# A change to a kernel

A Trainium2 kernel in raw Bass. Each change is traced through the code before it is run; then its result is given, and at the end why.

## The inputs

From the reference program:

~~~python
D_MODEL = 1024
BATCH = 1
SEQ = 512
DEPTH = 1
CONV_GROUPS = 8
ATTN_HEADS = 8
HEAD_DIM = D_MODEL // (CONV_GROUPS + ATTN_HEADS)
CONV_WIDTH = CONV_GROUPS * HEAD_DIM
ATTN_WIDTH = ATTN_HEADS * HEAD_DIM
MIX_WIDTH = CONV_WIDTH + ATTN_WIDTH
IN_WIDTH = 3 * CONV_WIDTH + 3 * ATTN_WIDTH
CONV_K = 3
MOBA_BLOCK = 256
MOBA_TOPK = 3
ATTN_Q_CHUNK = 64
PEER_HEADS = 8
PEER_NKEYS = 128
PEER_N_EXPERTS = PEER_NKEYS * PEER_NKEYS
PEER_DKEY = 256
PEER_TOPK = 16
PEER_TOKEN_CHUNK = 128
NORM_EPS = 1e-6
NEG_INF = -1e30
kernel_name = "hybrid_conv_moba_peer_block"
_drawn_inputs = setup_inputs
def setup_inputs(seed: int = 0) -> dict:
    key = jax.random.key(seed)
    ks = jax.random.split(key, 16)
    D = D_MODEL
    def nrm(k, shape, scale):
        return jax.random.normal(k, shape, jnp.float32) * scale
    return {
        "x": nrm(ks[0], (BATCH, SEQ, D), 1.0),
        "c": nrm(ks[1], (BATCH, D), 1.0),
        "ada_w": nrm(ks[2], (DEPTH, D, 6 * D), 0.5 * D ** -0.5),
        "ada_b": nrm(ks[3], (DEPTH, 6 * D), 0.02),
        "mix_pre_gain": 1.0 + nrm(ks[4], (DEPTH, D), 0.02),
        "mix_post_gain": 1.0 + nrm(ks[5], (DEPTH, D), 0.02),
        "w_in": nrm(ks[6], (DEPTH, D, IN_WIDTH), D ** -0.5),
        "conv_w": nrm(ks[7], (DEPTH, CONV_K, CONV_WIDTH), CONV_K ** -0.5),
        "group_gain": 1.0 + nrm(ks[8], (DEPTH, MIX_WIDTH), 0.02),
        "w_out": nrm(ks[9], (DEPTH, MIX_WIDTH, D), MIX_WIDTH ** -0.5),
        "ffn_pre_gain": 1.0 + nrm(ks[10], (DEPTH, D), 0.02),
        "ffn_post_gain": 1.0 + nrm(ks[11], (DEPTH, D), 0.02),
        "peer_wq": nrm(ks[12], (DEPTH, D, PEER_HEADS * PEER_DKEY), D ** -0.5),
        "peer_keys": nrm(ks[13], (DEPTH, PEER_HEADS, 2, PEER_NKEYS, PEER_DKEY // 2), (PEER_DKEY // 2) ** -0.5),
        "peer_u": nrm(ks[14], (DEPTH, PEER_N_EXPERTS, D), D ** -0.5),
        "peer_v": nrm(ks[15], (DEPTH, PEER_N_EXPERTS, D), D ** -0.5),
    }
def setup_inputs(seed=0):
    import zlib
    import numpy as np
    out = dict(_drawn_inputs(seed))
    spreads = {}
    factors = {}
    for name, (base, spread) in spreads.items():
        noise = np.random.default_rng([zlib.crc32(name.encode()), seed]).standard_normal(out[name].shape)
        drawn = base * np.exp(spread * noise) if base else spread * noise
        out[name] = __import__('jax').numpy.asarray(drawn.astype(out[name].dtype))
    for name, factor in factors.items():
        out[name] = (out[name] * factor).astype(out[name].dtype)
    return out
~~~

## The kernel

This version passes the check below. Parts that the changes do not touch are left out, as marked.

~~~python
from contextlib import ExitStack
import numpy as np
import concourse.bass as bass
from concourse import mybir
from concourse.alu_op_type import AluOpType as ALU
ACT = mybir.ActivationFunctionType
F32 = mybir.dt.float32
F16 = mybir.dt.float16
BF16 = mybir.dt.bfloat16
U32 = mybir.dt.uint32
AX = mybir.AxisListType
P = 128
D = 1024
T = 512
KC = D // P
TT = T // P
HD = 64
NCONV = 4
NHEAD = 8
PH = 8
NK = 128
# ... lines 22 to 25 left out
W_SCALE = 256.0
# ... lines 27 to 36 stand in the diff
for _j in range(4):
    PAIRS += [("wout", 2 * _j), ("ada", 40 + 2 * _j)]
# ... lines 39 to 41 left out
SLOTS = 4
RING = 4
# ... lines 44 to 55 left out
GBLK = 64
NV_S0 = SPLIT0["v"]
class Chain:
    def __init__(self, eng, sem):
        self.eng, self.sem, self.base, self.n = eng, sem, 0, 0
    def link(self, ins):
        self.n += 1
        ins.then_inc(self.sem, 1)
        self.eng.wait_ge(self.sem, self.base + self.n)
    def enter(self, it, steps):
        self.start, self.base, self.n = self.n, it * steps + self.n, 0
# ... lines 67 to 73 stand in the diff
        def sb(name, shape, dt=F32):
            return ctx.enter_context(nc.sbuf_tensor(name, shape, dt))
        def sem(name):
            return ctx.enter_context(nc.semaphore(name))
        bank = [ctx.enter_context(nc.psum_tensor(f"bank{b}", [P, 512], F32)) for b in range(8)]
# ... lines 79 to 81 left out
        x_sb = sb("x_sb", [P, KC, T])
        act_hi = sb("act_hi", [P, KC, T], F16)
        act_lo = sb("act_lo", [P, KC, T], F16)
        y_sb = sb("y_sb", [P, KC, T])
        big = sb("big", [P, 16384])
        par_sb = sb("par_sb", [P, NPAR])
# ... lines 88 to 94 stand in the diff
        ones = sb("ones", [P, P])
        group_ones = sb("group_ones", [P, P])
# ... lines 97 to 99 left out
        iota_f = sb("iota_f", [P, P], F16)
# ... lines 101 to 106 stand in the diff
            v_ = big[:, at:at + n]
            names = " ".join(f"a{j}" for j in range(len(shape)))
# ... lines 109 to 120 stand in the diff
        assert at <= 16384
        gate_buf, _ = carve(0, (2, NK, GBLK))
        at = 0
        a_in, at = carve(at, (4, T))
        g_in, at = carve(at, (4, T))
        wgt, at = carve(at, (2, T))
        wgt_hi = big[:, at:at + 4 * T // 2].bitcast(F16).rearrange("p (r t) -> p r t", r=4)
# ... lines 128 to 135 stand in the diff
        top_v = sb("top_v", [P, TT, K16])
# ... lines 137 to 158 left out
        s_par = sem("params_in")
        s_x = sem("x_in")
        s_keys = sem("keys_in")
        s_stage = [sem(f"stage_in{j}") for j in range(SLOTS)]
        s_const = sem("consts_ready")
        s_hi = sem("hi_ready")
# ... lines 165 to 183 stand in the diff
        s_nmax = sem("negmax_ready")
        s_exp = sem("exp_ready")
        s_norm = sem("probs_ready")
        s_ptr = sem("probs_transposed")
# ... lines 188 to 197 stand in the diff
        s_rank = sem("rank_ready")
# ... lines 199 to 208 left out
        s_oha = [sem(f"oh_a_ready{j}") for j in range(2)]
        s_gb = [sem(f"gate_bank_ready{j}") for j in range(2)]
        s_gev = [sem(f"gates_evacuated{j}") for j in range(2)]
# ... lines 212 to 216 left out
        s_whi = sem("weighted_hi_ready")
# ... lines 218 to 225 stand in the diff
        s_apart = sem("waits_apart")
        PRIMED = 1
        block = ctx.enter_context(nc.Block())
        def apart(eng):
            eng.sem_inc(s_apart, 1)
        def landed(eng, kind, i):
            p = PAIR_AT[(kind, i - i % 2)]
            eng.wait_ge(s_stage[p % SLOTS], 16 * (p // SLOTS + 1))
            return stage[:, p % SLOTS, i % 2, :]
        def landed8(eng, pair0, it, j):
            eng.wait_ge(s_stage[j // 2 % SLOTS], it * 16 + 16 * (pair0 // SLOTS + j // 8 + 1))
            return stage[:, j // 2 % SLOTS, j % 2, :]
# ... lines 238 to 243 stand in the diff
                sp.dma_start(stage[:, slot, :, :], chunks.rearrange("n p f -> p n f")).then_inc(s_stage[slot], 16)
            def freed(p):
                kind, i = PAIRS[p]
                if kind == "ada":
                    sp.wait_ge(s_ada, ADA_SEEN[p])
                else:
                    sp.wait_ge(s_lo, SPLIT0[kind] + i + 2)
# ... lines 251 to 263 stand in the diff
            for s in range(SLOTS):
# ... lines 265 to 301 left out
            def v_group(it, last):
                for half in range(2):
# ... lines 304 to 306 left out
                    if not (last and half):
                        for j in range(4):
                            sp.wait_ge(s_w32, it * 8 + 4 * half + j + 1)
# ... lines 310 to 312 left out
            with sp.Fori(0, NE // 8 - 1) as it:
# ... lines 314 to 320 stand in the diff
        def _(pool):
# ... lines 322 to 336 left out
                              allow_small_or_imprecise_dtypes=True))
# ... lines 338 to 350 stand in the diff
                    pool.wait_ge(s_rank, it * 2 + r + 1)
# ... lines 352 to 357 left out
            with pool.Fori(0, GCH // 2) as it:
                for r in range(2):
# ... lines 360 to 365 left out
                    for t in range(GTOK):
# ... lines 367 to 372 stand in the diff
            def hi(s, piece):
                act.activation(w_hi[:, s % RING, :, :].rearrange("p a b -> p (a b)"), piece, ACT.Copy,
                               scale=W_SCALE).then_inc(s_hi, 1)
            def hi_at(s):
                if s < SPLIT0["wq"]:
                    kind = "win" if s < SPLIT0["wout"] else "wout"
                    piece = landed(act, kind, s - SPLIT0[kind])
                else:
                    piece = landed8(act, WQ_PAIR0, 0, s - SPLIT0["wq"])
# ... lines 382 to 416 stand in the diff
                if i < 4:
                    ins = act.activation(qT[:, i, :], src, ACT.Copy, scale=UNSCALE * HD ** -0.5)
                elif i < 8:
                    ins = act.activation(kT[:, i - 4, :], src, ACT.Copy, scale=UNSCALE)
                else:
                    if i >= 10:
                        act.wait_ge(s_vtr, i - 9)
# ... lines 424 to 430 stand in the diff
# ... lines 431 to 433 left out
                    act.activation(probs[:, b, 0:w], bank[2 + b][:, 0:w], ACT.Exp, bias=negmax[:, b:b + 1],
                                   accum_out=psum_row[:, b:b + 1]).then_inc(s_exp, 1)
                if 1 <= k <= UNITS:
# ... lines 437 to 439 left out
# ... lines 440 to 477 stand in the diff
                    act.wait_ge(s_ps[j % 2], it * 4 + j // 2 + PRIMED)
                    act.activation(pq[:, j % 2, :], bank[j % 2][:, :], ACT.Copy, scale=UNSCALE
                                   ).then_inc(s_evac[j % 2], 1)
# ... lines 481 to 529 left out
            with act.Fori(0, NE // 8 - 1) as it:
# ... lines 531 to 545 stand in the diff
            def lo(s, ring, piece):
# ... lines 547 to 550 left out
            def lo_at(s):
                if s < SPLIT0["wq"]:
                    kind = "win" if s < SPLIT0["wout"] else "wout"
                    piece = landed(dve, kind, s - SPLIT0[kind])
# ... lines 555 to 595 stand in the diff
# ... lines 596 to 598 left out
# ... lines 599 to 605 stand in the diff
                    dve.wait_ge(s_score, n + 1)
                    if n >= 2:
# ... lines 608 to 622 stand in the diff
                        ch.link(dve.tensor_scalar(y_sb[:, j, :], conv_in[:, j, 0:T], tap[0], None, ALU.mult))
                        for t in (1, 2):
# ... lines 625 to 631 stand in the diff
                    lo_at(i + RING)
                if k < UNITS:
# ... lines 634 to 636 left out
# ... lines 637 to 677 stand in the diff
                    ins = dve.max(vals[q][:, 0:8], srcs[q])
# ... lines 679 to 746 left out
            for j in range(8):
                if j == 1:
# ... lines 749 to 751 left out
                    dve.scalar_tensor_tensor(out=sv, in0=sv, scalar=G_SCALE,
# ... lines 753 to 759 stand in the diff
                    ch.link(dve.tensor_copy(gateT[:, :], bank[4][:, :]))
                    ch.link(dve.tensor_copy(gate16[:, :], gateT[:, :]))
                    dve.tensor_copy(idxT[:, 2, :], gate16[:, :])
                    dve.tensor_tensor(idxT[:, 3, :], gateT[:, :], gate16[:, :], ALU.subtract).then_inc(s_idx, 1)
# ... lines 764 to 795 left out
            with dve.Fori(0, NE // 8 - 1) as it:
# ... lines 797 to 856 stand in the diff
                    pe.wait_ge(s_vtok, j - 1)
                for kt in range(TT):
                    ins = pe.transpose(bank[4 + j % 2][:, P * kt:P * kt + P], vT[:, j % 2, P * kt:P * kt + P],
# ... lines 860 to 871 stand in the diff
# ... lines 872 to 887 left out
            def values(n):
# ... lines 889 to 891 left out
                if n % 8 == 0 and n:
                    pe.wait_ge(s_ya, n // 8)
                for kt in range(qt + 1):
# ... lines 895 to 905 stand in the diff
# ... lines 906 to 908 left out
                if 1 <= k <= UNITS:
# ... lines 910 to 936 stand in the diff
            def peer_scores(it, j):
                pe.wait_ge(s_evac[j % 2], it * 4 + 16 + j // 2 + 1)
                pe.wait_ge(s_psr[j % 2], it * 4 + j // 2 + PRIMED)
                for tt in range(TT):
                    ins = pe.matmul(bank[2 + j % 2][:, NK * tt:NK * tt + NK], pq[:, j % 2, P * tt:P * tt + P],
# ... lines 942 to 953 stand in the diff
# ... lines 954 to 959 left out
            with pe.Fori(0, UNITS // 8) as it:
                for j in range(8):
# ... lines 962 to 968 stand in the diff
                        for tt in range(TT):
                            ins = pe.transpose(bank[2 + q][:, P * tt:P * tt + P], src[:, P * tt:P * tt + P],
                                               ident[:, :])
                    ins.then_inc(s_gtr, 1)
# ... lines 973 to 1022 left out
def tiles(w):
    k, n = w.shape
    return np.ascontiguousarray(w.reshape(k // P, P, n // P, P).transpose(2, 1, 0, 3)).reshape(n // P, P, k)
def columns(vec):
    return vec.reshape(-1, P).T
def kernel(**inputs):
    import concourse.bacc as bacc
    from concourse.bass_utils import run_bass_kernel_spmd as run
    i = {k: np.asarray(a) for k, a in inputs.items()}
# ... lines 1032 to 1043 stand in the diff
        "u": np.ascontiguousarray(i["peer_u"][0].reshape(NE, P, KC, P).transpose(0, 3, 2, 1)).reshape(NE, P, D),
# ... lines 1045 to 1054 left out
~~~

## The check

Each version is built for the chip and then run in the instruction-level simulator with its race detector on. The run must end, and the outputs must be finite and agree with the reference within bounds. A version can fail by a data race, a semaphore race, a deadlock, NaN or inf, wrong values, a read of memory that it has not written, or a refusal by the build. The simulator fills memory that was never written with NaN and refuses most reads of bytes that still belong to an earlier tile.

## Change 1, to the kernel above

~~~diff
--- before.py
+++ after.py
@@ -27,10 +27,13 @@
 G_SCALE = 64.0
 UNSCALE = 1.0 / W_SCALE
 Y_UNSCALE = 1.0 / (W_SCALE * G_SCALE)
-PG1, PG1P, PGG, PG2, PG2P, PC_, PB, PCW = 0, 8, 16, 24, 32, 40, 48, 96
-NPAR = 96 + 3 * NCONV
+PG1, PG1P, PGG, PG2, PG2P, PB, PCW = 0, 8, 16, 24, 32, 40, 88
+NPAR = 88 + 3 * NCONV
 SH1, SC1, GT1, SH2, SC2, GT2 = (8 * j for j in range(6))
-WIN_ORDER = list(range(12, 24)) + list(range(4, 12)) + list(range(0, 4))
+WIN_ORDER = list(range(12, 24)) + [t for j in range(NCONV) for t in (4 + j, 8 + j, j)]
+NORM_ORDER = (0, 4, 1, 5, 6, 2, 7, 3)
+NORM_STEP = (9, 11, 18, 20, 26, 28, 34, 36)
+STEPS = 40
 PAIRS = [("ada", 2 * j) for j in range(8)]
 for _j in range(12):
     PAIRS += [("win", 2 * _j), ("ada", 16 + 2 * _j)]
@@ -67,7 +70,7 @@
     def leave(self, steps, times):
         assert self.n == steps, (self.n, steps)
         self.base, self.n = 0, self.start + steps * times
-def build(nc, xT, par, ada, win, wout, wq, keys, u, v, out):
+def build(nc, xT, c_row, par, ada, win, wout, wq, keys, u, v, out):
     a_dram = nc.dram_tensor("act_spill", (NE, P, T), F32, kind="Internal").ap()
     g_dram = nc.dram_tensor("gate_spill", (T // GBLK, P, NK, GBLK), F32, kind="Internal").ap()
     with ExitStack() as ctx:
@@ -88,7 +91,6 @@
         mod = sb("mod", [P, 48])
         amul = sb("amul", [P, 2, KC])
         gmul = sb("gmul", [P, 2, KC])
-        silu_c = sb("silu_c", [P, KC])
         norm_tmp = sb("norm_tmp", [P, 6, T])
         rstd, sq, tmp = (norm_tmp[:, 2 * j:2 * j + 2, :] for j in range(3))
         a_out = norm_tmp[:, 2:6, :]
@@ -101,6 +103,7 @@
         iota16 = sb("iota16", [P, K16])
         eps_sb = sb("eps_sb", [P, 1])
         keys_sb = sb("keys_sb", [P, 2 * PH, NK])
+        silu_c = keys_sb[:, 0:KC, :].rearrange("p h n -> p (h n)")
         pq = sb("pq", [P, 2, T])
         def carve(at, shape):
             n = int(np.prod(shape))
@@ -109,12 +112,14 @@
             if len(shape) > 1:
                 v_ = v_.rearrange(f"p ({names}) -> p {names}", **{f"a{j}": s for j, s in enumerate(shape)})
             return v_, at + n
+        x_rstd, _ = carve(0, (KC, T))
+        mix_out, _ = carve(0, (KC, T))
         at = 0
         qT, at = carve(at, (4, T))
         kT, at = carve(at, (4, T))
         vT, at = carve(at, (2, T))
         v_tok, at = carve(at, (TT, 512))
-        gcT, at = carve(at, (4, T))
+        gcT, at = carve(at, (2, T))
         conv_in, at = carve(at, (4, T + 2))
         probs, at = carve(at, (2, T))
         probsT, at = carve(at, (2, T))
@@ -128,8 +133,11 @@
         at += 4 * T // 2
         wgt_lo = big[:, at:at + 4 * T // 2].bitcast(F16).rearrange("p (r t) -> p r t", r=4)
         at += 4 * T // 2
+        y_first = norm_tmp[:, 0, :]
         y_f, at = carve(at, (KC, T))
         assert at <= 16384
+        y16 = y_sb[:, :, :].rearrange("p a b -> p (a b)").bitcast(F16).rearrange("p (a b) -> p a b", a=KC)
+        y_hi, y_lo = y16[:, :, 0:T], y16[:, :, T:2 * T]
         negmax = sb("negmax", [P, 2])
         psum_row = sb("psum_row", [P, 2])
         rrow = sb("rrow", [P, 2])
@@ -165,19 +173,19 @@
         s_lo = sem("lo_ready")
         s_tile = sem("tile_done")
         s_evac = [sem(f"tile_evacuated{j}") for j in range(2)]
+        s_c = sem("c_in")
         s_silu = sem("silu_ready")
-        s_ada = sem("ada_used")
+        s_ada = sem("mod_column_ready")
         s_mod = sem("mod_ready")
         s_sq = sem("squares_ready")
         s_stat = sem("squares_summed")
-        s_root = sem("root_ready")
+        s_log = sem("log_ready")
         s_rstd = sem("rstd_ready")
         s_rused = sem("rstd_used")
         s_xr = sem("x_rstd_ready")
         s_act32 = sem("act32_ready")
         s_acthi = sem("act_hi_ready")
         s_actlo = sem("act_lo_ready")
-        s_qk = sem("qkv_ready")
         s_vtr = sem("v_transposed")
         s_vtok = sem("v_tok_ready")
         s_score = sem("scores_ready")
@@ -188,10 +196,8 @@
         s_pT = sem("probsT_ready")
         s_pv = sem("pv_done")
         s_ya = sem("attn_out_ready")
-        s_yc = sem("conv_out_ready")
-        s_gc = sem("gc_ready")
-        s_yw = sem("mixer_out_ready")
-        s_x1 = sem("x1_ready")
+        s_res = sem("mixer_residual_ready")
+        s_x1 = [sem(f"x1_ready{j}") for j in range(2)]
         s_pq = sem("peer_q_ready")
         s_ps = [sem(f"peer_scores_ready{j}") for j in range(2)]
         s_psr = [sem(f"peer_scores_read{j}") for j in range(2)]
@@ -218,8 +224,8 @@
         s_wlo = sem("weighted_lo_ready")
         s_ysum = sem("y_summed")
         s_fin0 = sem("y_first_evacuated")
-        s_fin = sem("y_odd_evacuated")
-        s_fin2 = sem("out_ready")
+        s_fres = sem("final_residual_ready")
+        s_fin2 = [sem(f"out_ready{j}") for j in range(2)]
         s_out = sem("out_stored")
         s_dve = sem("dve_chain")
         s_act = sem("act_chain")
@@ -238,6 +244,7 @@
         @block.sync
         def _(sp):
             sp.dma_start(par_sb[:, :], par).then_inc(s_par, 16)
+            sp.dma_start(silu_c, c_row.to_broadcast([P, D])).then_inc(s_c, 16)
             sp.dma_start(x_sb[:, :, :], xT).then_inc(s_x, 16)
             src = {"ada": ada, "win": win, "wout": wout}
             def load_pair(slot, chunks):
@@ -251,13 +258,11 @@
             for p, (kind, i) in enumerate(PAIRS):
                 if p >= SLOTS:
                     freed(p - SLOTS)
-                j = WIN_ORDER[i] if kind == "win" else i
-                load_pair(p % SLOTS, src[kind][j:j + 2])
-                if p == 20:
-                    sp.dma_start(keys_sb[:, :, :], keys).then_inc(s_keys, 16)
+                load_pair(p % SLOTS, src[kind][i:i + 2])
             for s in range(SLOTS):
                 freed(WQ_PAIR0 - SLOTS + s)
                 load_pair(s, wq[2 * s:2 * s + 2])
+            sp.dma_start(keys_sb[:, :, :], keys).then_inc(s_keys, 16)
             def load_next(w, row, s0, s):
                 sp.wait_ge(s_lo, s0 + 2 * s + 2)
                 load_pair(s, w[bass.ds(row + 2 * s, 2)])
@@ -314,7 +319,7 @@
                 v_group(it, False)
             v_group(NE // 8 - 1, True)
             for kc in range(KC):
-                sp.wait_ge(s_fin2, kc + 1)
+                sp.wait_ge(s_fin2[kc % 2], kc // 2 + 1)
                 sp.dma_start(out[:, kc, :], y_f[:, kc, :]).then_inc(s_out, 16)
             sp.wait_ge(s_out, 16 * KC)
         @block.gpsimd
@@ -338,13 +343,19 @@
             ch.link(pool.iota(iota16[:, :], pattern=[[1, K16]], base=0, channel_multiplier=0,
                               allow_small_or_imprecise_dtypes=True))
             pool.memset(conv_in[:, :, 0:2], 0.0).then_inc(s_const, 1)
-            for part, tiles in ((0, 0), (1, 24), (2, 32)):
-                if tiles:
-                    pool.wait_ge(s_tile, tiles)
-                for kc in range(KC):
-                    m = KC * part + kc
-                    pool.wait_ge(s_act32, m + 1)
-                    pool.tensor_copy(act_hi[:, kc, :], tmp[:, m % 2, :]).then_inc(s_acthi, 1)
+            for m, y in enumerate(NORM_ORDER):
+                if y < NCONV:
+                    i = 12 + 3 * y + 2
+                    pool.wait_ge(s_evac[i % 2], i // 2 + 1)
+                else:
+                    pool.wait_ge(s_ya, y - NCONV + 1)
+                pool.wait_ge(s_stat, KC + m - 1)
+                pool.tensor_tensor(out=sq[:, m % 2, :], in0=y_sb[:, y, :], in1=y_sb[:, y, :], op=ALU.mult
+                                   ).then_inc(s_sq, 1)
+            for kc in range(1, KC, 2):
+                pool.wait_ge(s_res, kc + 1)
+                pool.tensor_tensor(out=x_sb[:, kc, :], in0=x_sb[:, kc, :], in1=tmp[:, 1, :], op=ALU.add
+                                   ).then_inc(s_x1[1], 1)
             key_rows = all_i[:, :, :, :].rearrange("p t h k -> p (t h) k")
             with pool.Fori(0, UNITS // 2) as it:
                 for r in range(2):
@@ -367,6 +378,10 @@
                         ins = pool.tensor_scalar(oh_b[:, r, t, :], iota_f[:, :], scal[:, r, 1, t:t + 1], None,
                                                  ALU.is_equal)
                     ins.then_inc(s_ohb, 1)
+            for kc in range(1, KC, 2):
+                pool.wait_ge(s_fres, kc + 1)
+                pool.tensor_tensor(out=y_f[:, kc, :], in0=x_sb[:, kc, :], in1=tmp[:, 1, :], op=ALU.add
+                                   ).then_inc(s_fin2[1], 1)
         @block.scalar
         def _(act):
             ch = Chain(act, s_act)
@@ -382,35 +397,32 @@
                 if s >= RING:
                     act.wait_ge(s_tile, s - RING + 1)
                 hi(s, piece)
-            def square(m, src):
+            def square(m, src, scale=1.0):
                 if m >= 2:
                     act.wait_ge(s_stat, m - 1)
-                act.activation(sq[:, m % 2, :], src, ACT.Square).then_inc(s_sq, 1)
-            def root(r, m, src, width):
+                return act.activation(sq[:, m % 2, :], src, ACT.Square, scale=scale)
+            def inverse_root(r, m, src, width):
                 act.wait_ge(s_stat, m + 1)
                 if r >= 2:
                     act.wait_ge(s_rused, r - 1)
-                act.activation(rstd[:, r % 2, :], src, ACT.Sqrt, bias=eps_sb[:, :],
-                               scale=1.0 / width).then_inc(s_root, 1)
-            def scale_shift(which, shift, part):
-                for kc in range(KC):
-                    act.wait_ge(s_xr, KC * which + kc + 1)
-                    act.activation(tmp[:, kc % 2, :], tmp[:, kc % 2, :], ACT.Identity,
-                                   bias=mod[:, shift + kc:shift + kc + 1],
-                                   scale=amul[:, which, kc:kc + 1]).then_inc(s_act32, 1)
-            for r in range(2):
-                act.sem_inc(s_gev[r], PRIMED)
-            act.wait_ge(s_par, 16)
-            act.activation(silu_c[:, :], par_sb[:, PC_:PC_ + KC], ACT.Silu).then_inc(s_silu, 1)
+                act.activation(rstd[:, r % 2, :], src, ACT.Ln, bias=eps_sb[:, :],
+                               scale=1.0 / width).then_inc(s_log, 1)
+                act.wait_ge(s_log, r + 1)
+                act.activation(rstd[:, r % 2, :], rstd[:, r % 2, :], ACT.Exp, scale=-0.5).then_inc(s_rstd, 1)
+            act.wait_ge(s_c, 16)
+            act.activation(silu_c, silu_c, ACT.Silu).then_inc(s_silu, 1)
             act.wait_ge(s_x, 16)
             act.wait_ge(s_const, 1)
             for kc in range(KC):
-                square(kc, x_sb[:, kc, :])
-            root(0, KC - 1, bank[6][:, :], D)
+                square(kc, x_sb[:, kc, :]).then_inc(s_sq, 1)
+            inverse_root(0, KC - 1, bank[6][:, :], D)
             act.wait_ge(s_mod, 1)
-            scale_shift(0, SH1, 0)
-            for s in range(RING):
-                hi_at(s)
+            act.wait_ge(s_xr, KC)
+            for kc in range(KC):
+                act.activation(act_hi[:, kc, :], x_rstd[:, kc, :], ACT.Identity, bias=mod[:, SH1 + kc:SH1 + kc + 1],
+                               scale=amul[:, 0, kc:kc + 1]).then_inc(s_acthi, 1)
+                if kc % 2:
+                    hi_at(kc // 2)
             for i in range(12):
                 act.wait_ge(s_tile, i + 1)
                 src = bank[i % 2][:, :]
@@ -424,7 +436,7 @@
                     ins = act.activation(vT[:, i % 2, :], src, ACT.Copy, scale=UNSCALE)
                 ins.then_inc(s_evac[i % 2], 1)
                 hi_at(i + RING)
-            for k in range(36):
+            for k in range(STEPS):
                 if k < UNITS:
                     n, b = k, k % 2
                     w = P * (n % TT + 1)
@@ -440,38 +452,41 @@
                     if n >= 2:
                         act.wait_ge(s_pv, n - 1)
                     act.activation(probsT[:, b, 0:w], bank[4 + b][:, 0:w], ACT.Copy).then_inc(s_pT, 1)
-                if k % 3 == 2:
+                if k % 3 == 2 and k < 36:
                     i = 12 + k // 3
-                    if i < 16:
+                    if i % 3 == 0:
                         act.wait_ge(s_tile, i + 1)
-                        act.activation(gcT[:, i - 12, :], bank[i % 2][:, :], ACT.Copy,
+                        if i >= 18:
+                            act.wait_ge(s_evac[(i - 5) % 2], (i - 5) // 2 + 1)
+                        act.activation(gcT[:, i // 3 % 2, :], bank[i % 2][:, :], ACT.Copy,
                                        scale=UNSCALE).then_inc(s_evac[i % 2], 1)
                     hi_at(i + RING)
-                if k >= 9 and (k - 9) % 8 == 0:
+                if k >= 9 and (k - 9) % 8 == 0 and k < 34:
                     pair = (k - 9) // 8
                     act.wait_ge(s_pv, 8 * pair + 8)
                     act.activation(y_sb[:, NCONV + pair, :], bank[6][:, :], ACT.Copy).then_inc(s_ya, 1)
-            act.wait_ge(s_ya, 4)
-            act.wait_ge(s_yc, 4)
-            for j in range(KC + 1):
-                if j < KC:
-                    square(KC + j, y_sb[:, j, :])
-                if j:
-                    root(j, KC + j - 1, bank[2 + (j - 1) % 2][:, :], HD)
+                for m, y in enumerate(NORM_ORDER):
+                    if k == NORM_STEP[m] + 1:
+                        inverse_root(1 + m, KC + m, bank[7][:, :], HD)
+                    if k == NORM_STEP[m] + 2:
+                        act.wait_ge(s_act32, m + 1)
+                        act.activation(y_hi[:, y, :], tmp[:, m % 2, :], ACT.Copy).then_inc(s_acthi, 1)
             for i in range(KC):
                 act.wait_ge(s_tile, 24 + i + 1)
-                act.activation(y_sb[:, i, :], bank[i % 2][:, :], ACT.Copy, scale=UNSCALE
-                               ).then_inc(s_evac[i % 2], 1)
+                act.activation(mix_out[:, i, :], bank[i % 2][:, :], ACT.Copy, scale=UNSCALE)
+                square(2 * KC + i, bank[i % 2][:, :], UNSCALE).then_inc(s_evac[i % 2], 1)
                 act.wait_ge(s_evac[i % 2], (24 + i) // 2 + 1)
-                square(2 * KC + i, y_sb[:, i, :])
+                act.sem_inc(s_sq, 1)
                 hi_at(24 + i + RING)
-            root(9, 3 * KC - 1, bank[5][:, :], D)
-            for kc in range(KC):
-                act.wait_ge(s_x1, kc + 1)
-                square(3 * KC + kc, x_sb[:, kc, :])
-            root(10, 4 * KC - 1, bank[6][:, :], D)
-            act.wait_ge(s_mod, 2)
-            scale_shift(1, SH2, 2)
+            inverse_root(9, 3 * KC - 1, bank[5][:, :], D)
+            for kc in range(KC):
+                act.wait_ge(s_x1[kc % 2], kc // 2 + 1)
+                square(3 * KC + kc, x_sb[:, kc, :]).then_inc(s_sq, 1)
+            inverse_root(10, 4 * KC - 1, bank[6][:, :], D)
+            for kc in range(KC):
+                act.wait_ge(s_act32, KC + kc + 1)
+                act.activation(act_hi[:, kc, :], tmp[:, kc % 2, :], ACT.Identity,
+                               bias=mod[:, SH2 + kc:SH2 + kc + 1]).then_inc(s_acthi, 1)
             with act.Fori(0, 2) as it:
                 for j in range(8):
                     act.wait_ge(s_tile, it * 8 + 32 + j + 1)
@@ -531,15 +546,11 @@
                 v_group(it, False)
             v_group(NE // 8 - 1, True)
             act.wait_ge(s_ysum, 1)
-            for kc in range(0, KC, 2):
-                ch.link(act.activation(y_f[:, kc, :], bank[kc][:, :], ACT.Copy, scale=Y_UNSCALE))
-                if kc == 0:
-                    act.sem_inc(s_fin0, 1)
-            for kc in range(KC):
-                if kc % 2:
-                    act.wait_ge(s_fin, kc // 2 + 1)
-                square(4 * KC + kc, y_f[:, kc, :])
-            root(11, 5 * KC - 1, bank[0][:, :], D)
+            act.wait_ge(s_fin0, 1)
+            for kc in range(KC):
+                square(4 * KC + kc, y_first[:, :] if kc == 0 else bank[kc][:, :],
+                       1.0 if kc == 0 else Y_UNSCALE).then_inc(s_sq, 1)
+            inverse_root(11, 5 * KC - 1, bank[0][:, :], D)
         @block.vector
         def _(dve):
             ch = Chain(dve, s_dve)
@@ -555,41 +566,41 @@
                 else:
                     piece = landed8(dve, WQ_PAIR0, 0, s - SPLIT0["wq"])
                 lo(s, s % RING, piece)
-            def act_lo_of(m):
-                dve.wait_ge(s_acthi, m + 1)
-                dve.tensor_tensor(act_lo[:, m % KC, :], tmp[:, m % 2, :], act_hi[:, m % KC, :], ALU.subtract
-                                  ).then_inc(s_actlo, 1)
-            def invert(r):
-                dve.wait_ge(s_root, r + 1)
-                dve.reciprocal(rstd[:, r % 2, :], rstd[:, r % 2, :]).then_inc(s_rstd, 1)
-                dve.wait_ge(s_rstd, r + 1)
-            def norm_rows(which, r, part):
-                for kc in range(KC + 1):
-                    if kc < KC:
-                        if kc >= 2:
-                            dve.wait_ge(s_actlo, KC * part + kc - 1)
-                        ins = dve.tensor_tensor(tmp[:, kc % 2, :], x_sb[:, kc, :], rstd[:, r % 2, :], ALU.mult)
-                        ins.then_inc(s_xr, 1)
-                        if kc == KC - 1:
-                            dve.wait_ge(s_xr, KC * (which + 1))
-                            dve.sem_inc(s_rused, 1)
-                    if kc:
-                        act_lo_of(KC * part + kc - 1)
-            for r in range(2):
-                dve.sem_inc(s_psr[r], PRIMED)
-                dve.sem_inc(s_oha[r], PRIMED)
+            def ada_column(i):
+                w = landed(dve, "ada", i)
+                dve.tensor_tensor_reduce(out=w, in0=w, in1=silu_c, scale=1.0, scalar=0.0, op0=ALU.mult,
+                                         op1=ALU.add, accum_out=mod[:, i:i + 1]).then_inc(s_ada, 1)
             dve.wait_ge(s_par, 16)
+            dve.wait_ge(s_silu, 1)
+            for i in range(12):
+                ada_column(i)
+            dve.wait_ge(s_x, 16)
+            dve.wait_ge(s_rstd, 1)
+            for kc in range(KC):
+                dve.tensor_tensor(x_rstd[:, kc, :], x_sb[:, kc, :], rstd[:, 0, :], ALU.mult).then_inc(s_xr, 1)
+            for i in range(12, 16):
+                ada_column(i)
+            dve.sem_inc(s_rused, 1)
             dve.wait_ge(s_ada, 16)
-            ch.link(dve.tensor_tensor(mod[:, 0:16], bank[7][:, 0:16], par_sb[:, PB:PB + 16], ALU.add))
+            ch.link(dve.tensor_tensor(mod[:, 0:16], mod[:, 0:16], par_sb[:, PB:PB + 16], ALU.add))
             dve.scalar_tensor_tensor(out=amul[:, 0, :], in0=mod[:, SC1:SC1 + 8], scalar=1.0,
                                      in1=par_sb[:, PG1:PG1 + 8], op0=ALU.add, op1=ALU.mult).then_inc(s_mod, 1)
-            dve.wait_ge(s_x, 16)
-            invert(0)
-            norm_rows(0, 0, 0)
-            for s in range(RING):
-                lo_at(s)
+            dve.wait_ge(s_mod, 1)
+            for kc in range(KC):
+                if kc >= 2:
+                    dve.wait_ge(s_actlo, kc - 1)
+                ch.link(dve.tensor_scalar(tmp[:, kc % 2, :], x_rstd[:, kc, :], amul[:, 0, kc:kc + 1],
+                                          mod[:, SH1 + kc:SH1 + kc + 1], ALU.mult, ALU.add))
+                dve.wait_ge(s_acthi, kc + 1)
+                dve.tensor_tensor(act_lo[:, kc, :], tmp[:, kc % 2, :], act_hi[:, kc, :], ALU.subtract
+                                  ).then_inc(s_actlo, 1)
+                if kc % 2:
+                    lo_at(kc // 2)
             for i in range(12):
                 lo_at(i + RING)
+                if i % 2:
+                    ada_column(16 + i - 1)
+                    ada_column(16 + i)
                 if i >= 9:
                     dve.wait_ge(s_vtr, i - 8)
                     dve.tensor_copy(v_tok[:, :, P * (i - 9):P * (i - 8)],
@@ -599,7 +610,7 @@
             dve.tensor_copy(v_tok[:, :, 3 * P:4 * P], bank[5][:, :].rearrange("p (a b) -> p a b", a=TT)
                             ).then_inc(s_vtok, 1)
             dve.wait_ge(s_const, 1)
-            for k in range(36):
+            for k in range(STEPS):
                 n, b = k, k % 2
                 w = P * (n % TT + 1)
                 if k < UNITS:
@@ -608,15 +619,15 @@
                         dve.wait_ge(s_exp, n - 1)
                     dve.tensor_reduce(negmax[:, b:b + 1], bank[2 + b][:, 0:w], AX.X, ALU.max,
                                       negate=True).then_inc(s_nmax, 1)
-                if k % 3 == 2:
+                if k % 3 == 2 and k < 36:
                     i = 12 + k // 3
                     src = bank[i % 2][:, :]
-                    j = i % 4
-                    if 16 <= i < 20:
+                    j = (i - 12) // 3
+                    if i % 3 == 1:
                         dve.wait_ge(s_tile, i + 1)
-                        dve.wait_ge(s_evac[j % 2], 7 + j // 2)
+                        dve.wait_ge(s_evac[(i - 1) % 2], (i - 1) // 2 + 1)
                         dve.scalar_tensor_tensor(out=conv_in[:, j, 2:T + 2], in0=src, scalar=UNSCALE,
-                                                 in1=gcT[:, j, :], op0=ALU.mult, op1=ALU.mult
+                                                 in1=gcT[:, (i - 1) // 3 % 2, :], op0=ALU.mult, op1=ALU.mult
                                                  ).then_inc(s_evac[i % 2], 1)
                         dve.wait_ge(s_evac[i % 2], i // 2 + 1)
                         tap = [par_sb[:, PCW + 3 * j + t:PCW + 3 * j + t + 1] for t in range(3)]
@@ -625,7 +636,7 @@
                             ch.link(dve.scalar_tensor_tensor(out=y_sb[:, j, :], in0=conv_in[:, j, t:T + t],
                                                              scalar=tap[t], in1=y_sb[:, j, :],
                                                              op0=ALU.mult, op1=ALU.add))
-                    if i >= 20:
+                    if i % 3 == 2:
                         dve.wait_ge(s_tile, i + 1)
                         dve.scalar_tensor_tensor(out=y_sb[:, j, :], in0=src, scalar=UNSCALE, in1=y_sb[:, j, :],
                                                  op0=ALU.mult, op1=ALU.mult).then_inc(s_evac[i % 2], 1)
@@ -637,41 +648,63 @@
                     ch.link(dve.reciprocal(rrow[:, b:b + 1], psum_row[:, b:b + 1]))
                     dve.tensor_scalar(probs[:, b, 0:w], probs[:, b, 0:w], rrow[:, b:b + 1], None, ALU.mult
                                       ).then_inc(s_norm, 1)
-            for b in range(2):
-                dve.wait_ge(s_evac[b], 12)
-            dve.sem_inc(s_yc, 4)
-            dve.wait_ge(s_ada, 40)
-            ch.link(dve.tensor_tensor(mod[:, 16:40], bank[7][:, 16:40], par_sb[:, PB + 16:PB + 40], ALU.add))
-            ch.link(dve.tensor_tensor(gmul[:, 0, :], mod[:, GT1:GT1 + 8], par_sb[:, PG1P:PG1P + 8], ALU.mult))
-            dve.scalar_tensor_tensor(out=amul[:, 1, :], in0=mod[:, SC2:SC2 + 8], scalar=1.0,
-                                     in1=par_sb[:, PG2:PG2 + 8], op0=ALU.add, op1=ALU.mult).then_inc(s_mod, 1)
-            for j in range(KC):
-                invert(1 + j)
-                dve.wait_ge(s_actlo, KC + j - 1)
-                dve.scalar_tensor_tensor(out=tmp[:, j % 2, :], in0=y_sb[:, j, :],
-                                         scalar=par_sb[:, PGG + j:PGG + j + 1], in1=rstd[:, (1 + j) % 2, :],
-                                         op0=ALU.mult, op1=ALU.mult).then_inc(s_act32, 1)
-                dve.wait_ge(s_act32, KC + j + 1)
-                dve.sem_inc(s_rused, 1)
-                act_lo_of(KC + j)
+                for m, y in enumerate(NORM_ORDER):
+                    if k == NORM_STEP[m] + 2:
+                        dve.wait_ge(s_rstd, 1 + m + 1)
+                        dve.wait_ge(s_actlo, KC + m - 1)
+                        dve.scalar_tensor_tensor(out=tmp[:, m % 2, :], in0=y_sb[:, y, :],
+                                                 scalar=par_sb[:, PGG + y:PGG + y + 1], in1=rstd[:, (1 + m) % 2, :],
+                                                 op0=ALU.mult, op1=ALU.mult).then_inc(s_act32, 1)
+                    if k == NORM_STEP[m] + 3:
+                        dve.wait_ge(s_acthi, KC + m + 1)
+                        dve.sem_inc(s_rused, 1)
+                        dve.tensor_tensor(y_lo[:, y, :], tmp[:, m % 2, :], y_hi[:, y, :], ALU.subtract
+                                          ).then_inc(s_actlo, 1)
+                if k % 6 == 5 and k < 36:
+                    i = 12 + k // 3
+                    ada_column(16 + i - 1)
+                    ada_column(16 + i)
             for i in range(KC):
                 lo_at(24 + i + RING)
+                if i % 2:
+                    ada_column(40 + i - 1)
+                    ada_column(40 + i)
             dve.wait_ge(s_ada, 48)
-            ch.link(dve.tensor_tensor(mod[:, 40:48], bank[4][:, 0:8], par_sb[:, PB + 40:PB + 48], ALU.add))
+            ch.link(dve.tensor_tensor(mod[:, 16:48], mod[:, 16:48], par_sb[:, PB + 16:PB + 48], ALU.add))
+            dve.tensor_tensor(gmul[:, 0, :], mod[:, GT1:GT1 + 8], par_sb[:, PG1P:PG1P + 8], ALU.mult)
             ch.link(dve.tensor_tensor(gmul[:, 1, :], mod[:, GT2:GT2 + 8], par_sb[:, PG2P:PG2P + 8], ALU.mult))
-            invert(9)
+            dve.tensor_scalar(gmul[:, 1, :], gmul[:, 1, :], Y_UNSCALE, None, ALU.mult)
+            ch.link(dve.scalar_tensor_tensor(out=amul[:, 1, :], in0=mod[:, SC2:SC2 + 8], scalar=1.0,
+                                             in1=par_sb[:, PG2:PG2 + 8], op0=ALU.add, op1=ALU.mult))
+            dve.wait_ge(s_rstd, 10)
             dve.wait_ge(s_actlo, 2 * KC)
             for kc in range(KC):
                 if kc >= 2:
-                    dve.wait_ge(s_x1, kc - 1)
-                ch.link(dve.scalar_tensor_tensor(out=tmp[:, kc % 2, :], in0=y_sb[:, kc, :],
-                                                 scalar=gmul[:, 0, kc:kc + 1], in1=rstd[:, 1, :],
-                                                 op0=ALU.mult, op1=ALU.mult))
-                dve.tensor_tensor(x_sb[:, kc, :], x_sb[:, kc, :], tmp[:, kc % 2, :], ALU.add).then_inc(s_x1, 1)
-            dve.wait_ge(s_x1, KC)
+                    dve.wait_ge(s_x1[kc % 2], kc // 2)
+                dve.scalar_tensor_tensor(out=tmp[:, kc % 2, :], in0=mix_out[:, kc, :],
+                                         scalar=gmul[:, 0, kc:kc + 1], in1=rstd[:, 1, :],
+                                         op0=ALU.mult, op1=ALU.mult).then_inc(s_res, 1)
+                if kc % 2 == 0:
+                    dve.wait_ge(s_res, kc + 1)
+                    dve.tensor_tensor(x_sb[:, kc, :], x_sb[:, kc, :], tmp[:, 0, :], ALU.add).then_inc(s_x1[0], 1)
+            dve.wait_ge(s_res, KC)
             dve.sem_inc(s_rused, 1)
-            invert(10)
-            norm_rows(1, 10, 2)
+            dve.wait_ge(s_x1[0], KC // 2)
+            dve.wait_ge(s_x1[1], KC // 2)
+            dve.wait_ge(s_rstd, 11)
+            for kc in range(KC + 1):
+                if kc < KC:
+                    if kc >= 2:
+                        dve.wait_ge(s_actlo, 2 * KC + kc - 1)
+                    dve.scalar_tensor_tensor(out=tmp[:, kc % 2, :], in0=x_sb[:, kc, :], scalar=amul[:, 1, kc:kc + 1],
+                                             in1=rstd[:, 0, :], op0=ALU.mult, op1=ALU.mult).then_inc(s_act32, 1)
+                if kc:
+                    dve.wait_ge(s_acthi, 2 * KC + kc)
+                    dve.scalar_tensor_tensor(out=act_lo[:, kc - 1, :], in0=tmp[:, (kc - 1) % 2, :],
+                                             scalar=mod[:, SH2 + kc - 1:SH2 + kc], in1=act_hi[:, kc - 1, :],
+                                             op0=ALU.add, op1=ALU.subtract).then_inc(s_actlo, 1)
+            dve.wait_ge(s_act32, 2 * KC)
+            dve.sem_inc(s_rused, 1)
             def top16(n, vals, idx, srcs, works):
                 apart(dve)
                 for q in range(n):
@@ -753,7 +786,7 @@
                                              in1=sel_sum[:, :].unsqueeze(2).to_broadcast([P, UNITS, K16]),
                                              op0=ALU.mult, op1=ALU.mult).then_inc(s_gate, 1)
                 lo(g * 8 + SPLIT0["u"] + j + RING, j % RING, landed8(dve, U_PAIR0, g, j + RING))
-                if j == 5:
+                if j == 6:
                     dve.wait_ge(s_gtr, 1)
                     dve.tensor_copy(idxT[:, 0, :], bank[2][:, :])
                     dve.tensor_copy(idxT[:, 1, :], bank[3][:, :])
@@ -797,60 +830,51 @@
                 v_group(it, False)
             v_group(NE // 8 - 1, True)
             dve.wait_ge(s_ysum, 1)
-            for kc in range(1, KC, 2):
-                dve.tensor_scalar(y_f[:, kc, :], bank[kc][:, :], Y_UNSCALE, None, ALU.mult).then_inc(s_fin, 1)
-            invert(11)
+            dve.tensor_scalar(y_first, bank[0][:, :], Y_UNSCALE, None, ALU.mult).then_inc(s_fin0, 1)
+            dve.wait_ge(s_rstd, 12)
             for kc in range(KC):
                 if kc >= 2:
-                    dve.wait_ge(s_fin2, kc - 1)
-                ch.link(dve.scalar_tensor_tensor(out=tmp[:, kc % 2, :], in0=y_f[:, kc, :],
-                                                 scalar=gmul[:, 1, kc:kc + 1], in1=rstd[:, 1, :],
-                                                 op0=ALU.mult, op1=ALU.mult))
-                dve.tensor_tensor(y_f[:, kc, :], x_sb[:, kc, :], tmp[:, kc % 2, :], ALU.add).then_inc(s_fin2, 1)
+                    dve.wait_ge(s_fin2[kc % 2], kc // 2)
+                if kc == 0:
+                    ch.link(dve.tensor_scalar(gmul[:, 0, 0:1], gmul[:, 1, 0:1], 1.0 / Y_UNSCALE, None, ALU.mult))
+                dve.scalar_tensor_tensor(out=tmp[:, kc % 2, :], in0=y_first if kc == 0 else bank[kc][:, :],
+                                         scalar=gmul[:, 0, 0:1] if kc == 0 else gmul[:, 1, kc:kc + 1],
+                                         in1=rstd[:, 1, :], op0=ALU.mult, op1=ALU.mult).then_inc(s_fres, 1)
+                if kc % 2 == 0:
+                    dve.wait_ge(s_fres, kc + 1)
+                    dve.tensor_tensor(y_f[:, kc, :], x_sb[:, kc, :], tmp[:, 0, :], ALU.add).then_inc(s_fin2[0], 1)
         @block.tensor
         def _(pe):
-            def ada_chunk(i):
-                w = landed(pe, "ada", i)
-                dst, col = (bank[7], i) if i < 40 else (bank[4], i - 40)
-                for kc in range(KC):
-                    ins = pe.matmul(dst[:, col:col + 1], w[:, P * kc:P * kc + P], silu_c[:, kc:kc + 1],
-                                    start=(kc == 0), stop=(kc == KC - 1))
-                ins.then_inc(s_ada, 1)
             def stat(m, kc, n, lhs, dst):
                 pe.wait_ge(s_sq, m + 1)
                 pe.matmul(dst[:, :], lhs[:, :], sq[:, m % 2, :], start=(kc == 0), stop=(kc == n - 1)
                           ).then_inc(s_stat, 1)
-            def part(s, ring, p, dst):
+            def part(s, ring, p, dst, rhs=(act_hi, act_lo), order=range(KC), ready=None):
                 if p == 0:
                     pe.wait_ge(s_hi, s + 1)
                 if p == 2:
                     pe.wait_ge(s_lo, s + 1)
                 w = w_lo if p == 2 else w_hi
-                a = act_lo if p == 1 else act_hi
-                for kc in range(KC):
-                    ins = pe.matmul(dst[:, :], w[:, ring, kc, :], a[:, kc, :], start=(p == 0 and kc == 0),
-                                    stop=(p == 2 and kc == KC - 1))
+                a = rhs[p == 1]
+                for n, kc in enumerate(order):
+                    if ready is not None and p < 2:
+                        pe.wait_ge((s_acthi, s_actlo)[p], ready + n + 1)
+                    ins = pe.matmul(dst[:, :], w[:, ring, kc, :], a[:, kc, :], start=(p == 0 and n == 0),
+                                    stop=(p == 2 and n == KC - 1))
                 if p == 2:
                     ins.then_inc(s_tile, 1)
-            def tile(s, ring, dst):
+            def tile(s, ring, dst, **more):
                 for p in range(3):
-                    part(s, ring, p, dst)
-            def tile_at(s):
+                    part(s, ring, p, dst, **more)
+            def tile_at(s, **more):
                 pe.wait_ge(s_evac[s % 2], s // 2)
-                tile(s, s % RING, bank[s % 2])
+                tile(s, s % RING, bank[s % 2], **more)
             for r in range(2):
                 pe.sem_inc(s_ps[r], PRIMED)
                 pe.sem_inc(s_gb[r], PRIMED)
-            pe.wait_ge(s_silu, 1)
-            for i in range(8):
-                ada_chunk(i)
             pe.wait_ge(s_const, 1)
             for kc in range(KC):
                 stat(kc, kc, KC, ones, bank[6])
-            for i in range(8, 16):
-                ada_chunk(i)
-            pe.wait_ge(s_acthi, KC)
-            pe.wait_ge(s_actlo, KC)
             def v_transpose(j):
                 pe.wait_ge(s_evac[j % 2], 4 + j // 2 + 1)
                 if j >= 2:
@@ -860,12 +884,9 @@
                                        ident[:, :])
                 ins.then_inc(s_vtr, 1)
             for i in range(12):
-                tile_at(i)
+                tile_at(i, **({"ready": 0} if i == 0 else {}))
                 if i >= 9:
                     v_transpose(i - 9)
-                if i % 2:
-                    ada_chunk(16 + i - 1)
-                    ada_chunk(16 + i)
             def scores(n):
                 h, qt, b = 2 * (n // 8) + n % 8 // 4, n % 4, n % 2
                 r0 = HD * (h % 2)
@@ -895,11 +916,17 @@
                     ins = pe.matmul(bank[6][r0:r0 + HD, P * qt:P * qt + P], v_tok[:, kt, HD * h:HD * h + HD],
                                     probsT[:, b, P * kt:P * kt + P], start=(kt == 0), stop=(kt == qt))
                 ins.then_inc(s_pv, 1)
-            for k in range(36):
+            for k in range(STEPS):
                 i = 12 + k // 3
-                if k % 3 == 0:
-                    pe.wait_ge(s_evac[i % 2], i // 2)
-                part(i, i % RING, k % 3, bank[i % 2])
+                if k < 36:
+                    if k % 3 == 0:
+                        pe.wait_ge(s_evac[i % 2], i // 2)
+                    part(i, i % RING, k % 3, bank[i % 2])
+                for m in range(KC):
+                    if k == NORM_STEP[m] + 1:
+                        if m:
+                            pe.wait_ge(s_log, m + 1)
+                        stat(KC + m, 0, 1, group_ones, bank[7])
                 if k == 0:
                     v_transpose(3)
                 if k == 1:
@@ -910,27 +937,13 @@
                     transposes(k - 1)
                 if 2 <= k <= UNITS + 1:
                     values(k - 2)
-                if k % 6 == 5:
-                    ada_chunk(16 + i - 1)
-                    ada_chunk(16 + i)
-            for j in range(KC):
-                if j >= 2:
-                    pe.wait_ge(s_root, j)
-                stat(KC + j, 0, 1, group_ones, bank[2 + j % 2])
-            pe.wait_ge(s_acthi, 2 * KC)
-            pe.wait_ge(s_actlo, 2 * KC)
             for i in range(KC):
-                tile_at(24 + i)
+                tile_at(24 + i, rhs=(y_hi, y_lo), order=NORM_ORDER, **({"ready": KC} if i == 0 else {}))
                 if i:
                     stat(2 * KC + i - 1, i - 1, KC, ones, bank[5])
-                if i % 2:
-                    ada_chunk(40 + i - 1)
-                    ada_chunk(40 + i)
             stat(3 * KC - 1, KC - 1, KC, ones, bank[5])
             for kc in range(KC):
                 stat(3 * KC + kc, kc, KC, ones, bank[6])
-            pe.wait_ge(s_acthi, 3 * KC)
-            pe.wait_ge(s_actlo, 3 * KC)
             pe.wait_ge(s_keys, 16)
             for b in range(2):
                 pe.wait_ge(s_evac[b], 16)
@@ -942,12 +955,17 @@
                                     keys_sb[:, bass.ds(it * 8 + j, 1), :].rearrange("p a n -> p (a n)"),
                                     start=True, stop=True)
                 ins.then_inc(s_ps[j % 2], 1)
-            with pe.Fori(0, 2) as it:
-                for j in range(8):
-                    pe.wait_ge(s_evac[j % 2], it * 4 + 16 + j // 2)
-                    tile(it * 8 + 32 + j, j % RING, bank[j % 2])
-                    if j:
-                        peer_scores(it, j - 1)
+            def peer_tile(it, j, **more):
+                pe.wait_ge(s_evac[j % 2], it * 4 + 16 + j // 2)
+                tile(it * 8 + 32 + j, j % RING, bank[j % 2], **more)
+                if j:
+                    peer_scores(it, j - 1)
+            for j in range(8):
+                peer_tile(0, j, **({"ready": 2 * KC} if j == 0 else {}))
+            peer_scores(0, 7)
+            with pe.Fori(1, 2) as it:
+                for j in range(8):
+                    peer_tile(it, j)
                 peer_scores(it, 7)
             for b in range(2):
                 pe.wait_ge(s_evac[b], 24)
@@ -962,7 +980,7 @@
                     expert_tile(it, j)
             for j in range(8):
                 expert_tile(UNITS // 8, j)
-                if j == 2:
+                if j == 5:
                     pe.wait_ge(s_gate, 1)
                     pe.wait_ge(s_seli, UNITS)
                     for q, src in enumerate((sel_i[:, 0, :], sel_i[:, 1, :], sel_v[:, :])):
@@ -1032,12 +1050,13 @@
     conv = i["conv_w"][0].reshape(3, NCONV, P).transpose(2, 1, 0).reshape(P, 3 * NCONV)
     arrays = {
         "xT": np.ascontiguousarray(i["x"][0].T.reshape(KC, P, T).transpose(1, 0, 2)),
+        "c_row": np.ascontiguousarray(i["c"]),
         "par": np.ascontiguousarray(np.concatenate([
             columns(i["mix_pre_gain"][0]), columns(i["mix_post_gain"][0]), columns(i["group_gain"][0]),
-            columns(i["ffn_pre_gain"][0]), columns(i["ffn_post_gain"][0]), columns(i["c"][0]),
+            columns(i["ffn_pre_gain"][0]), columns(i["ffn_post_gain"][0]),
             columns(i["ada_b"][0]), conv], axis=1)),
-        "ada": tiles(i["ada_w"][0]),
-        "win": tiles(i["w_in"][0]),
+        "ada": np.ascontiguousarray(i["ada_w"][0].T).reshape(48, P, D),
+        "win": np.ascontiguousarray(tiles(i["w_in"][0])[WIN_ORDER]),
         "wout": tiles(i["w_out"][0]),
         "wq": tiles(i["peer_wq"][0]),
         "keys": np.ascontiguousarray(i["peer_keys"][0].reshape(2 * PH, NK, P).transpose(2, 0, 1)),
~~~

### Trace

1. Hunks, in order.
- Constants: PC_ dropped, new WIN_ORDER, NORM_ORDER, NORM_STEP, STEPS = 40.
- Buffers: `silu_c` becomes a view of keys_sb; `x_rstd` and `mix_out` sit on big[0:4096]; gcT has 2 slots; `y_first` is norm_tmp slot 0; `y_hi`/`y_lo` are fp16 views of y_sb.
- Semaphores: s_c, s_log, s_res and s_fres are new; s_x1 and s_fin2 become pairs; s_root, s_qk, s_yc, s_gc, s_yw and s_fin go.
- sync: loads c_row, and moves the keys load after the first wq loads.
- gpsimd: squares y, adds odd residuals, and no longer makes act_hi.
- scalar: Ln/Exp root, act_hi, y_hi, mix_out; its priming loop is deleted.
- vector: ada columns by reduce, norms inside the attention loop; its priming loop is deleted.
- tensor: no ada matmuls, per-chunk `ready` waits, stats into bank 7, first peer round peeled, gate transposes at j == 5 instead of 2.
- host: c_row, transposed ada, pre-ordered win.

2. Is silu_c overwritten too early? The keys DMA is issued after `freed(WQ_PAIR0 - SLOTS + s)` for s = 3. With 8 + 24 + 8 = 40 pairs, that is pair 39, ada 46/47. If ADA_SEEN counts columns (its lines are left out), it waits s_ada for 48, so every silu_c read is complete. silu_c is 8*128 = 1024 floats, equal to D. It is loaded under s_c, activated, and released by s_silu.

3. Does the ada stream starve? DVE uses columns 0-11, then 12-15, which frees pairs 0-7, so pairs 8-11 load. At i = 1 it does lo_at(5), then columns 16,17 (pair 9), so pair 13 loads before pair 14 is needed at i = 2. A middle trip, k = 5: columns 28,29 are pair 21, whose slot came from pair 17, columns 24,25. Wout at i = 1 uses 40,41 (pair 33), which frees pair 37. The last, i = 7, uses 46,47. No cycle appears here.

4. x_rstd lies over qT and kT. ACT writes qT[0] after s_tile 1. Tile 0 waits s_acthi up to 8 and s_actlo up to 8, and both streams read x_rstd first. DVE rereads its own x_rstd after `dve.wait_ge(s_ada, 16)` and s_mod, both attached to later DVE instructions; the Trainium skill (tensor engine page) calls the VectorE queue strict FIFO. mix_out is written after s_tile 25, which follows all score matmuls; matmuls complete in program order by the same page.

5. Normalisation schedule. m = 0, y = 0: tile 14 is evacuated at k = 8, and Pool waits s_evac[0] >= 8 (tiles 0, 2, ..., 14). PE runs stat at k = 10 and ACT takes Ln/Exp at 10. DVE writes tmp at 11, ACT y_hi at 11, DVE y_lo at 12. m = 4, y = 6: s_ya 3 comes at k = 25, stat at 27. m = 7, y = 3: tile 23 at k = 35, stat at 37, lo at 39, which is below 40. Bank 7 is reused after `pe.wait_ge(s_log, m + 1)`: the root r = m gives s_log m + 1. The rstd slot for r = 1 + m needs s_rused >= m, and one plus m - 1 increments arrive in earlier steps. r = 9, 10, 11 need 8, 9, 10, and 9, 10, 11 are eventually given.

6. Does y_hi overwrite y_sb before it is read? y_hi occupies the first 1 KiB of each 2 KiB row. ACT waits s_act32 m + 1, which the DVE read of y_sb posts. Pool's square precedes it through s_sq, s_stat, s_log and s_rstd. The wout matmuls walk NORM_ORDER with `ready` = 8, so n = 0 waits 9. The order is consistent.

7. gcT with two slots: tile 18 reuses slot 0, and ACT waits s_evac[1] >= 7, the evacuation of tile 13, its reader. That holds.

8. Residual: DVE on even kc and Pool on odd, tmp slots guarded by s_x1[kc % 2] >= kc // 2. At kc = 3, s_x1[1] >= 1 is Pool's add of kc = 1. At kc = 7 it is >= 3. ACT waits kc // 2 + 1 on the matching semaphore. The final phase repeats this with s_fin2. Scaling: gmul[:, 1] carries Y_UNSCALE, and kc = 0 divides it out for y_first. The values agree.

9. Deleted blocks and their waits. ACT lost
`for r in range(2): act.sem_inc(s_gev[r], PRIMED)`.
DVE lost
`dve.sem_inc(s_psr[r], PRIMED)` and `dve.sem_inc(s_oha[r], PRIMED)`.
Do added lines restore them? The ACT stream goes from inverse_root straight to `act.wait_ge(s_c, 16)`. The DVE stream goes from ada_column straight to `dve.wait_ge(s_par, 16)`. No plus line names s_psr, s_oha or s_gev. Only PE keeps its own primes, on s_ps and s_gb.

10. Does a wait still count them? peer_scores is unchanged: `pe.wait_ge(s_psr[j % 2], it * 4 + j // 2 + PRIMED)`, with PRIMED = 1. The first call is peer_tile(0, 1), which calls peer_scores(0, 0): s_psr[0] >= 1, while the value is 0. That wait precedes the matmuls of bank[2] and their `then_inc(s_ps[0], 1)`. By its name and formula, s_psr counts score banks already read: at j = 2 it asks for 2, the prime plus the read of j = 0. The only other source is the reader's increment after it reads scores j = 0, which PE has not yet made. The reader's lines are left out, but they stand unchanged from a version in which the prime supplied this count. PE waits on a read of its own future output.

11. Does anything break the cycle? ACT evacuates pq tiles 0 and 1 at s_ps >= 1, met by PE's prime, then needs s_ps[0] >= 2 at j = 2, and stops. PE never reaches tile 2. DVE waits for scores, and sync waits for s_lo. The same shape would recur at s_oha and s_gev, later.

12. Weighing. The input norm, attention and wout phases trace clean, with no unordered access found before the peer phase. The missing s_psr prime is certain on every schedule and is met first, at peer_scores(0, 0). The forecast is a deadlock with PE stopped on s_psr[0] >= 1. The residual doubt is an unseen line that primes it.

Verdict before the run: it deadlocks (chance of passing: 4 in 100).

### Result

The version deadlocked.

~~~text
DeadlockException: Deadlock detected!
simulate(): machine quiescent with 21 timeline(s) still parked — deadlock:
  Core 0: DVE waits for PE, PE waits for DVE.
  The program has branches, so an instruction said to be still to come may never run.
  Core 0: DVE is stuck at I-3088 (EventSemaphore, just before kernel.py:711): peer_scores_ready0 (Sem140) is 1 and must be >= 2. PE I-6061 (Matmult, kernel.py:954) would add 1, but comes 3 instructions after I-6058, where PE is stuck; 7 more instructions would add to it.
  Core 0: PE is stuck at I-6058 (Matmult, kernel.py:954): peer_scores_read0 (Sem142) is 0 and must be >= 1. DVE I-3126 (EventSemaphore, just before kernel.py:738) would add 1, but comes 28 instructions after I-3088, where DVE is stuck; 3 more instructions would add to it.
  Core 0: SP is stuck at I-145 (DMACopy, kernel.py:251): lo_ready (Sem109) is 37 and must be >= 38. DVE I-3082 (TensorScalarPtr, kernel.py:559) adds 1 on each pass of its loop, and DVE is stuck in that loop at I-3088; 51 more instructions would add to it.
  Core 0: PL is stuck at I-8324 (FusedRegOps, just before kernel.py:364): rank_ready (Sem144) is 0 and m
~~~

## Trying a fix

Steps 9 to 11 found it. PE stops at peer_scores_read0 0, needing 1; DVE stops at peer_scores_ready0 1, needing 2. The repair must restore s_psr's prime, and s_oha's and s_gev's, lost by the same deletion. The Pool line is cut.

~~~diff
--- before.py
+++ after.py
@@ -410,4 +410,6 @@
                 act.wait_ge(s_log, r + 1)
                 act.activation(rstd[:, r % 2, :], rstd[:, r % 2, :], ACT.Exp, scale=-0.5).then_inc(s_rstd, 1)
+            for r in range(2):
+                act.sem_inc(s_gev[r], PRIMED)
             act.wait_ge(s_c, 16)
             act.activation(silu_c, silu_c, ACT.Silu).then_inc(s_silu, 1)
@@ -571,4 +573,7 @@
                 dve.tensor_tensor_reduce(out=w, in0=w, in1=silu_c, scale=1.0, scalar=0.0, op0=ALU.mult,
                                          op1=ALU.add, accum_out=mod[:, i:i + 1]).then_inc(s_ada, 1)
+            for r in range(2):
+                dve.sem_inc(s_psr[r], PRIMED)
+                dve.sem_inc(s_oha[r], PRIMED)
             dve.wait_ge(s_par, 16)
             dve.wait_ge(s_silu, 1)
~~~

Each of the six semaphores regains one increment at the head of the stream that gave it before, so peer_scores(0, 0) can pass and the first reads can follow. No buffer or step count changes. The risk is a fault the deadlock hid: the gate transposes moved to j == 5, or Pool and DVE sharing the final residual. Both trace clean in the printed lines, so a pass is likely. Chance of passing: 82 in 100.

The patched version passed the check.

The run confirms that the restored increments clear the deadlock and that no second fault shows in the simulator; it was not run on a chip. The patch cures the fault and gives up nothing of the change, since no added line waits. The gate transposes at `j == 5`, which the forecast calls clean, rest partly on left-out lines. The s_oha and s_gev primes were not run apart from s_psr's.

## Why change 1 failed

The rule comes from the code: a wait biased by `PRIMED` needs its initial increment, given by a stream that nothing holds back behind that wait. Before the change, ACT and DVE gave those increments ahead of their waits on `s_par`, so the first trip through the peer phase could pass.

A chip would hang too, since the Trainium skill's page on debugging hangs lists unsatisfiable semaphore waits as a cause.

The trace in hindsight. The trace's forecast was right. Steps 9 and 10 decided it, and they hold.

Step 11 has one false detail: ACT "needs s_ps[0] >= 2 at j = 2, and stops". ACT first meets `act.wait_ge(s_tile, it * 8 + 32 + j + 1)`, which asks for 35. PE has finished only tiles 32 and 33 of the peer phase, so s_tile is 34 and ACT stops there.

Step 10 rested on left-out reader lines; the message settles them by naming a DVE instruction behind the stuck one as the source of the next increment. Step 2 assumed the meaning of ADA_SEEN, whose lines are left out. The waits on s_oha and s_gev stand in left-out lines, so the printed code does not show the further faults that step 11 names there.

To carry over. When a change deletes or rewrites part of an engine's stream, list every semaphore increment it deletes and evaluate the first trip of each surviving wait on those semaphores. If the only remaining increment comes after work that the wait itself holds back, the kernel hangs.
